# A change to a kernel

A Trainium2 kernel in Tile for eight cores. Each change is traced through the code before it is run; then its result is given, and at the end why.

## The inputs

From the reference program:

~~~python
D_MODEL = 2048
BATCH = 1
SEQ = 256
DEPTH = 2
HEAD_DIM = 128
A_WIDTH = D_MODEL // 2
A_GROUPS = A_WIDTH // 128
CHUNK = 128
B_HEADS = (D_MODEL // 2) // HEAD_DIM
B_WIDTH = B_HEADS * HEAD_DIM
DILATED_PAIRS = ((128, 1), (512, 4), (2048, 16))
ATT_BLOCK = 128
C_HEADS = D_MODEL // HEAD_DIM
C_WIDTH = C_HEADS * HEAD_DIM
D_FF = 4 * D_MODEL
N_EVEN = (DEPTH + 1) // 2
N_ODD = DEPTH // 2
RMS_EPS = 1e-6
LN_EPS = 1e-5
kernel_name = "hybrid_gmlp_dilated_stickbreak_trunk"
_drawn_inputs = setup_float32
def setup_float32(seed: int = 0) -> dict:
    key = jax.random.key(0)
    ks = jax.random.split(key, 16)
    f32 = jnp.float32
    def nrm(k, shape, scale):
        return jax.random.normal(k, shape, f32) * scale
    def gain(k, shape):
        return 1.0 + 0.02 * jax.random.normal(k, shape, f32)
    return {
        "x": jax.random.normal(ks[0], (BATCH, SEQ, D_MODEL), f32),
        "norm_pre_mix": gain(ks[1], (DEPTH, D_MODEL)),
        "norm_post_mix": gain(ks[2], (DEPTH, D_MODEL)),
        "norm_pre_ffn": gain(ks[3], (DEPTH, D_MODEL)),
        "norm_post_ffn": gain(ks[4], (DEPTH, D_MODEL)),
        "ab_w_in": nrm(ks[5], (N_EVEN, D_MODEL, 2 * A_WIDTH + 3 * B_WIDTH), D_MODEL ** -0.5),
        "sgu_ln_g": gain(ks[6], (N_EVEN, A_WIDTH)),
        "sgu_ln_b": nrm(ks[7], (N_EVEN, A_WIDTH), 0.02),
        "sgu_w": nrm(ks[8], (N_EVEN, A_GROUPS, CHUNK, CHUNK), CHUNK ** -0.5),
        "sgu_b": 1.0 + nrm(ks[9], (N_EVEN, A_GROUPS, CHUNK), 0.1),
        "ab_w_out": nrm(ks[10], (N_EVEN, A_WIDTH + B_WIDTH, D_MODEL), (A_WIDTH + B_WIDTH) ** -0.5),
        "sb_w_in": nrm(ks[11], (N_ODD, D_MODEL, 3 * C_WIDTH), D_MODEL ** -0.5),
        "sb_w_out": nrm(ks[12], (N_ODD, C_WIDTH, D_MODEL), C_WIDTH ** -0.5),
        "ffn_w1": nrm(ks[13], (DEPTH, D_MODEL, D_FF), D_MODEL ** -0.5),
        "ffn_w2": nrm(ks[14], (DEPTH, D_FF, D_MODEL), D_FF ** -0.5),
    }
def setup_float32(seed=0):
    import zlib
    import numpy as np
    out = dict(_drawn_inputs(seed))
    spreads = {}
    factors = {'norm_post_mix': 2.941,
     'norm_pre_ffn': 3.245,
     'norm_post_ffn': 10.363,
     'sgu_ln_g': 6.931,
     'sgu_ln_b': 7.124}
    for name, (base, spread) in spreads.items():
        noise = np.random.default_rng([zlib.crc32(name.encode()), seed]).standard_normal(out[name].shape)
        drawn = base * np.exp(spread * noise) if base else spread * noise
        out[name] = __import__('jax').numpy.asarray(drawn.astype(out[name].dtype))
    for name, factor in factors.items():
        out[name] = (out[name] * factor).astype(out[name].dtype)
    return out
def setup_inputs():
    return {k: jnp.asarray(v).astype(jnp.bfloat16) for k, v in setup_float32(0).items()}
~~~

## The kernel

This version passes the check below.

~~~python
import ml_dtypes
import numpy as np
import concourse.bass as bass
import concourse.tile as tile
from concourse import mybir
F32 = mybir.dt.float32
BF16 = mybir.dt.bfloat16
ALU = mybir.AluOpType
ACT = mybir.ActivationFunctionType
AX = mybir.AxisListType
G8 = [list(range(8))]
NEG = -1.0e30
SC = 128.0 ** -0.5
EIGHT = ("core_a", "core_b", "hbm")
def input_shard_spec():
    return {
        "ffn_w1": (None, None, EIGHT),
        "ffn_w2": (None, EIGHT, None),
        "sb_w_out": (None, EIGHT, None),
    }
def _constants():
    p = np.arange(128)
    zsel = np.zeros((128, 240), np.float32)
    zsel[p, 112 + p % 16] = 1.0
    gmean = (p[:, None] % 16 == p[None, :] % 16).astype(np.float32) / 2048.0
    ident = np.eye(128, dtype=np.float32)
    d = p[:, None] + 128 - np.arange(256)[None, :]
    cnt = ((d >= 0) & (d <= 128)).astype(np.int64) + ((d >= 0) & (d % 4 == 0)) + ((d >= 0) & (d % 16 == 0))
    lnc = np.where(cnt > 0, np.log(np.maximum(cnt, 1)), NEG).astype(np.float32)
    dist = np.maximum(d, 0).astype(np.float32)
    negu = np.where(p[:, None] >= p[None, :], -1.0, 0.0).astype(np.float32)
    negone = -np.ones((128, 128), np.float32)
    mneg = np.where(p[:, None] >= p[None, :], NEG, 0.0).astype(np.float32)
    tril_t = (p[:, None] <= p[None, :]).astype(np.float32)
    selln = np.zeros((128, 4), np.float32)
    selln[np.arange(32), np.arange(32) % 4] = 1.0 / 1024.0
    slopes = np.exp2(-(np.arange(8, dtype=np.float32) + 1.0)).astype(np.float32)
    return {
        "gm": gmean,
        "l0": np.concatenate([selln, lnc], axis=1),
        "b0": np.concatenate([ident, tril_t, dist], axis=1).astype(ml_dtypes.bfloat16),
        "b1": np.concatenate([zsel, mneg], axis=1).astype(ml_dtypes.bfloat16),
        "l1": np.concatenate([negu, negone], axis=1),
        "slp": slopes.reshape(8, 1),
    }
def kernel(tc, ins, outs):
    nc = tc.nc
    out = outs[0]
    cst = {n: nc.inline_tensor(np.ascontiguousarray(v), f"c_{n}") for n, v in _constants().items()}
    from contextlib import ExitStack
    es = ExitStack()
    with es:
        P = es.enter_context(tc.sbuf_pool(name="persist", bufs=1))
        W = es.enter_context(tc.sbuf_pool(name="work", bufs=2))
        PA = es.enter_context(tc.psum_pool(name="pacc", bufs=3))
        PT = es.enter_context(tc.psum_pool(name="patt", bufs=2))
        PY = es.enter_context(tc.psum_pool(name="pys", bufs=1))
        PP = es.enter_context(tc.psum_pool(name="ptp", bufs=1))
        PS = es.enter_context(tc.psum_pool(name="psm", bufs=1))
        dep_info = mybir.DependencyInfo(mybir.DependencyClass.Sync, mybir.DependencyReason.DATA)
        chain = []
        def wdma(o, i, depth=4, gate=None):
            d = nc.sync.dma_start(out=o, in_=i)
            if gate is not None:
                tc.add_manual_dep(d.ins, gate.ins.name, dep_info, reason="gate")
            if len(chain) >= depth:
                tc.add_manual_dep(d.ins, chain[-depth].ins.name, dep_info, reason="throttle")
            chain.append(d)
        xb = [P.tile([128, 256], BF16, name=f"xb{h}") for h in range(2)]
        x32 = [P.tile([128, 256], F32, name=f"x32{h}") for h in range(2)]
        gmt = P.tile([128, 128], F32, name="gmt")
        idft = P.tile([128, 128], F32, name="idft")
        cl0 = P.tile([128, 260], F32, name="cl0")
        cb0 = P.tile([128, 512], BF16, name="cb0")
        cb1 = P.tile([128, 368], BF16, name="cb1")
        cl1 = P.tile([128, 256], F32, name="cl1")
        slp = P.tile([128, 1], F32, name="slp")
        gm, idf = gmt[:], idft[:]
        selln, lnc = cl0[0:32, 0:4], cl0[:, 4:260]
        idb, trilt, dist = cb0[:, 0:128], cb0[:, 128:256], cb0[:, 256:512]
        zsel, mneg = cb1[:, 0:240], cb1[:, 240:368]
        negu, negone = cl1[:, 0:128], cl1[:, 128:256]
        gains = {}
        for nm in ("norm_pre_mix", "norm_post_mix", "norm_pre_ffn", "norm_post_ffn"):
            for l in range(2):
                gains[nm, l] = P.tile([128, 256], BF16, name=f"g_{nm}{l}")
        hrecv = [[P.tile([128, 128, 16], BF16, name=f"hr{h}{k}") for k in range(2)] for h in range(2)]
        yrecv = [[P.tile([128, 2048], BF16, name=f"yr{h}{k}") for k in range(2)] for h in range(2)]
        frecv = [P.tile([128, 2048], BF16, name=f"fr{h}") for h in range(2)]
        rst = P.tile([32, 128], F32, name="rst")
        lnr = P.tile([1, 256], BF16, name="lnr")
        bs = P.tile([1, 128], BF16, name="bs")
        wsg = P.tile([128, 128], BF16, name="wsg")
        epsr = P.tile([128, 1], F32, name="epsr")
        ones1 = P.tile([1, 128], BF16, name="ones1")
        cc = es.enter_context(tc.collective(
            replica_groups=G8,
            shared_outs=[t[:] for h in range(2) for k in range(2) for t in (hrecv[h][k], yrecv[h][k])]
            + [frecv[0][:], frecv[1][:], rst[:]],
            sems=32))
        sems = list(cc.sems)
        E = mybir.EngineType
        es.enter_context(tc.manual_schedule(engines={E.PE, E.Activation, E.DVE, E.SP}))
        x = ins["x"]
        def load_gain(eng, nm, l):
            v = ins[nm][l].rearrange("(j c) -> j c", j=8).unsqueeze(1).to_broadcast([8, 16, 256])
            eng.dma_start(out=gains[nm, l][:], in_=v)
        pid = nc.sync.partition_id()
        nc.gpsimd.dma_start(out=cb0[:], in_=cst["b0"][:, :])
        load_gain(nc.scalar, "norm_pre_mix", 0)
        nc.scalar.dma_start(out=gmt[:], in_=cst["gm"][:, :])
        for h in range(2):
            nc.sync.dma_start(out=xb[h][:],
                              in_=x[0][bass.ds(pid * 16 + 128 * h, 16), :].rearrange("t (j c) -> j t c", j=8))
        wv0 = ins["ab_w_in"][0].rearrange("(kt p) (s n) -> p kt s n", p=128, s=5)
        win = {}
        wo_src0 = ins["ab_w_out"][0].rearrange("(s q) n -> q s n", s=2)
        wslot = [P.tile([128, 2, 16, 128], BF16, name=f"mix0_{i}", tag=f"mix{i}") for i in range(3)]
        def load_win(nm, s, qs=(0, 1), gate=None):
            if nm not in win:
                win[nm] = wslot[len(win) // 2][:, len(win) % 2]
            t = win[nm]
            for q in qs:
                wdma(t[:, 8 * q:8 * q + 8, :], wv0[:, 8 * q:8 * q + 8, s, bass.ds(pid * 128, 128)], 3, gate)
        load_win("va", 1)
        load_win("u", 0, (0,))
        wo0 = []
        def load_rest(gate):
            load_win("u", 0, (1,), gate)
            nc.sync.dma_start(out=cl0[:], in_=cst["l0"][:, :])
            nc.sync.dma_start(out=slp[:], in_=cst["slp"][bass.ds(pid, 1), :].to_broadcast([128, 1]))
            load_win("q", 2)
            nc.sync.dma_start(out=wsg[:], in_=ins["sgu_w"][0][bass.ds(pid, 1)].rearrange("o i j -> (o i) j"))
            nc.sync.dma_start(out=lnr[:, 0:128], in_=ins["sgu_ln_g"][0:1, bass.ds(pid * 128, 128)])
            nc.sync.dma_start(out=lnr[:, 128:256], in_=ins["sgu_ln_b"][0:1, bass.ds(pid * 128, 128)])
            nc.sync.dma_start(out=bs[:], in_=ins["sgu_b"][0][bass.ds(pid, 1), :])
            load_win("k", 3)
            load_win("vb", 4)
            for n in range(4):
                t = P.tile([128, 2, 512], BF16, name=f"wo{n}", tag=f"wo{n}")
                wdma(t[:], wo_src0[bass.ds(pid * 128, 128), :, 512 * n:512 * n + 512])
                wo0.append(t)
            nc.sync.dma_start(out=cb1[:], in_=cst["b1"][:, :])
            load_gain(nc.sync, "norm_post_mix", 0)
            load_gain(nc.sync, "norm_pre_ffn", 0)
        class Ffn:
            def __init__(self, l, pieces, depth):
                self.l, self.pieces, self.depth, self.i = l, pieces, depth, 0
                self.w1, self.w2, self.hid, self.part, self.last = [], [], {}, {}, {}
                self.s1 = ins["ffn_w1"][l].rearrange("(kt p) n -> p kt n", p=128)
                self.s2 = ins["ffn_w2"][l].rearrange("(kt p) n -> p kt n", p=128)
            def feed(self, n, gate=None):
                for _ in range(n):
                    c, q = divmod(self.i, self.pieces)
                    if c < 4:
                        if q == 0:
                            self.w1.append(P.tile([128, 16, 256], BF16, name=f"w1_{self.l}{c}", tag=f"w1_{c}"))
                        m = 16 // self.pieces
                        wdma(self.w1[c][:, m * q:m * q + m, :], self.s1[:, m * q:m * q + m, 256 * c:256 * c + 256],
                             self.depth, gate)
                    else:
                        c -= 4
                        if q == 0:
                            self.w2.append(P.tile([128, 8, 512], BF16, name=f"w2_{self.l}{c}", tag=f"w2_{c}"))
                        m = 8 // self.pieces
                        wdma(self.w2[c][:, m * q:m * q + m, :], self.s2[:, m * q:m * q + m, 512 * c:512 * c + 512],
                             self.depth, gate)
                    gate = None
                    self.i += 1
            def up(self, h, hsrc, c, hooks={}):
                if c == 0:
                    self.hid[h] = W.tile([128, 8, 128], BF16, name=f"hid{h}", bufs=1)
                hid = self.hid[h]
                ps = PA.tile([128, 512], F32, name="acc")
                for f in range(2):
                    for kt in range(16):
                        nc.tensor.matmul(ps[:, 128 * f:128 * f + 128], lhsT=self.w1[c][:, kt, 128 * f:128 * f + 128],
                                         rhs=hsrc[:, :, kt], start=(kt == 0), stop=(kt == 15))
                        hooks.get((2 * c + f, kt), lambda: None)()
                    if f == 1:
                        rl = W.tile([128, 256], F32, name="rl")
                        nc.scalar.activation(rl[:], ps[:, 0:256], ACT.Relu)
                        nc.vector.tensor_tensor(hid[:, 2 * c:2 * c + 2, :].rearrange("p a b -> p (a b)"),
                                                rl[:], rl[:], ALU.mult)
                    hooks.get(2 * c + f, lambda: None)()
            def down(self, h, **kw):
                return Reduce(h, [self.hid[h][:, i, :] for i in range(8)], self.w2, 1, **kw)
        def warm(n):
            ps = PA.tile([128, 512], F32, name="acc")
            for _ in range(n):
                nc.tensor.matmul(ps[:], lhsT=idb, rhs=cb0[:], start=True, stop=True)
        def rstd(ss, n):
            ps = PS.tile([128, n], F32, name="ps")
            nc.tensor.matmul(ps[:], lhsT=gm, rhs=ss, start=True, stop=True)
            r = W.tile([128, n], F32, name="rr")
            nc.scalar.activation(r[:], ps[:], ACT.Ln, bias=epsr[:])
            nc.scalar.activation(r[:], r[:], ACT.Exp, scale=-0.5)
            return r
        def sumsq(src, ss):
            junk = W.tile([128, 256], F32, name="junk")
            nc.scalar.activation(junk[:], src, ACT.Square, accum_out=ss)
        def scale_h(h, r, gain):
            hb = W.tile([128, 256], BF16, name="hb")
            nc.vector.scalar_tensor_tensor(hb[:], x32[h][:], r, gain[:], ALU.mult, ALU.mult)
            return hb
        def flip(hb):
            tp = PP.tile([128, 256], BF16, name="tp")
            for c in range(2):
                nc.tensor.transpose(tp[:, 128 * c:128 * c + 128], hb[:, 128 * c:128 * c + 128], idb)
            return tp
        def send_h(tp, dst):
            snd = W.tile([128, 256], BF16, name="snd")
            last = nc.vector.tensor_copy(snd[:].rearrange("p (t j a) -> p a j t", a=2, j=8),
                                  tp[:].rearrange("p (a j t) -> p a j t", a=2, j=8))
            sem = sems.pop(0)
            cc.remote_dma_broadcast_einops(
                dst[:].rearrange("p (r t) k -> p r (t k)", r=8), snd[:], remote_sem=sem, repeat="R p c -> S p R c")
            cc.wait_inc(sem, 16, acquire=[dst[:]])
            return last
        class Norm:
            def __init__(self, red, gpost, gpre=None, dst=None):
                self.h, self.recv, self.gpost, self.gpre, self.dst = red.h, red.recv, gpost, gpre, dst
                self.dve = red.dve
            def s1(self):
                h = self.h
                if self.dve:
                    y = self.recv[:].rearrange("p (r c) -> p r c", r=8)
                    t = W.tile([128, 4, 256], F32, name="ysum", bufs=1)
                    for n in (4, 2, 1):
                        src = y if n == 4 else t
                        nc.vector.tensor_tensor(t[:, 0:n, :], src[:, 0:n, :], src[:, n:2 * n, :], ALU.add)
                    ys = t[:, 0, :]
                else:
                    ys = PY.tile([128, 256], F32, name="ys")
                for j in range(0 if self.dve else 8):
                    nc.tensor.matmul(ys[:], lhsT=zsel[:, 112 - 16 * j:240 - 16 * j],
                                     rhs=self.recv[:, 256 * j:256 * j + 256], start=(j == 0), stop=(j == 7))
                self.ss = xss[h]
                self.yg = W.tile([128, 256], F32, name="yg")
                if self.gpre is None:
                    sumsq(ys[:], self.ss[:, 0:1])
                nc.vector.tensor_tensor(self.yg[:], ys[:], self.gpost[:], ALU.mult)
                if self.gpre is not None:
                    sumsq(ys[:], self.ss[:, 0:1])
                    jv = W.tile([128, 256], F32, name="jv")
                    nc.vector.scalar_tensor_tensor(jv[:], x32[h][:], 2.0, self.yg[:], ALU.mult, ALU.mult,
                                                   accum_out=self.ss[:, 2:3])
                    sumsq(self.yg[:], self.ss[:, 1:2])
            def s2(self):
                self.s2a()
                if self.gpre is not None:
                    self.s2b()
            def s2a(self, mid=lambda: None):
                h = self.h
                n = 1 if self.gpre is None else 4
                ps = PS.tile([128, n], F32, name="ps")
                nc.tensor.matmul(ps[:], lhsT=gm, rhs=self.ss[:, 0:n], start=True, stop=True)
                mid()
                r = W.tile([128, 1], F32, name="rr")
                nc.scalar.activation(r[:], ps[:, 0:1], ACT.Ln, bias=epsr[:])
                nc.scalar.activation(r[:], r[:], ACT.Exp, scale=-0.5)
                if n == 1:
                    xo = W.tile([128, 256], BF16, name="xo")
                    nc.vector.scalar_tensor_tensor(xo[:], self.yg[:], r[:], x32[h][:], ALU.mult, ALU.add)
                    self.fin(xo)
                    return
                m = W.tile([128, 4], F32, name="ms")
                nc.vector.tensor_copy(m[:], ps[:])
                na = W.tile([128, 1], F32, name="na")
                nc.vector.tensor_scalar_mul(na[:], m[:, 3:4], -1.0)
                self.ae = W.tile([128, 1], F32, name="ae")
                nc.vector.tensor_scalar_add(self.ae[:], m[:, 3:4], 1e-6)
                v = W.tile([128, 1], F32, name="mv")
                nc.vector.scalar_tensor_tensor(v[:], m[:, 1:2], r[:], m[:, 2:3], ALU.mult, ALU.add)
                nc.vector.scalar_tensor_tensor(v[:], v[:], r[:], na[:], ALU.mult, ALU.max)
                nc.vector.scalar_tensor_tensor(x32[h][:], self.yg[:], r[:], x32[h][:], ALU.mult, ALU.add)
                self.r, self.v = r, v
            def s2b(self):
                h, r, v = self.h, self.r, self.v
                r2 = W.tile([128, 1], F32, name="r2")
                nc.scalar.activation(r2[:], v[:], ACT.Ln, bias=self.ae[:])
                nc.scalar.activation(r2[:], r2[:], ACT.Exp, scale=-0.5)
                self.hb = scale_h(h, r2[:], self.gpre)
            def s4(self):
                self.s4t()
                self.s4c()
                self.s5()
            def s4t(self):
                self.tp = flip(self.hb)
            def s4c(self):
                self.sent = send_h(self.tp, self.dst)
            def s5(self):
                xss[self.h] = W.tile([128, 4], F32, name=f"ss{self.h}")
                sumsq(x32[self.h][:], xss[self.h][:, 3:4])
            def fin(self, xo):
                h = self.h
                np_ = 1 + h
                w = 2048 // np_
                for i in range(np_):
                    sem = sems.pop(0)
                    dst = frecv[h][:, w * i:w * i + w]
                    cc.remote_dma_broadcast_einops(dst, xo[128 // np_ * i:128 // np_ * (i + 1), :], remote_sem=sem,
                                                   repeat="R (j t) c -> S (R t) (j c)", sizes={"t": 16})
                    cc.wait_inc(sem, 16, acquire=[dst])
                    eng = nc.scalar if i else nc.sync
                    eng.dma_start(out=out[0][128 * h:128 * h + 128, w * i:w * i + w], in_=dst)
        class Reduce:
            def __init__(self, h, lhs, wchunks, k, widths=(512, 512, 512, 512), pieces=(2, 2), evac="avav", hooks={},
                         defer=(), dve=False):
                self.dve = dve
                self.recv, self.sends, self.evacs, self.h, self.k = yrecv[h][k], [], [], h, k
                self.part = W.tile([128, 2048], BF16, name=f"part{h}", bufs=1)
                nk = len(lhs)
                ends = [sum(pieces[:i + 1]) for i in range(len(pieces))]
                col = done = 0
                for idx, w in enumerate(widths):
                    n, off = divmod(col, 512)
                    ps = PA.tile([128, 512], F32, name="acc")
                    for i in range(nk):
                        nc.tensor.matmul(ps[:, 0:w], lhsT=lhs[i], rhs=wchunks[n][:, i, off:off + w],
                                         start=(i == 0), stop=(i == nk - 1))
                        hooks.get((8 + n, i), lambda: None)()
                    o = self.part[:, col:col + w]
                    self.evacs.append((nc.scalar.copy if evac[idx] == "a" else nc.vector.tensor_copy)(o, ps[:, 0:w]))
                    col += w
                    if idx + 1 in ends:
                        self.sends.append((done, col))
                        if len(self.sends) - 1 not in defer:
                            self.send(len(self.sends) - 1)
                        done = col
                    if off + w == 512:
                        hooks.get(8 + n, lambda: None)()
            def send(self, i):
                a, b = self.sends[i]
                sem = sems.pop(0)
                if self.dve:
                    dst = self.recv[a // 16:b // 16, :].rearrange("p (r c) -> p r c", r=8)
                    cc.remote_dma_broadcast_einops(dst, self.part[:, a:b], remote_sem=sem,
                                                   rearrange="R (S t) (j c) -> S (j t) R c", sizes={"t": 16, "c": 256})
                else:
                    dst = self.recv[:, a:b]
                    cc.remote_dma_broadcast_einops(dst, self.part[:, a:b], remote_sem=sem,
                                                   rearrange="R (S t) c -> S (R t) c")
                cc.wait_inc(sem, 16, acquire=[dst])
        nc.vector.memset(epsr[:], 1e-6)
        nc.vector.memset(ones1[:], 1.0)
        xss = [W.tile([128, 4], F32, name=f"ss{h}") for h in range(2)]
        nc.vector.tensor_copy(idf, idb)
        nc.scalar.preload_act_table_set("natural_log_exp_and_others")
        warm(2)
        r0 = []
        for h in range(2):
            if h == 0:
                sumsq(xb[h][:], xss[h][:, 3:4])
            else:
                jv = W.tile([128, 256], F32, name="jv")
                nc.vector.scalar_tensor_tensor(jv[:], xb[h][:], 1.0, xb[h][:], ALU.mult, ALU.mult,
                                               accum_out=xss[h][:, 3:4])
            r0.append(rstd(xss[h][:, 3:4], 1))
        hs = [hrecv[0][0], hrecv[1][0]]
        for h in range(2):
            hb = W.tile([128, 256], BF16, name="hb")
            nc.vector.scalar_tensor_tensor(hb[:], xb[h][:], r0[h][:], gains["norm_pre_mix", 0][:], ALU.mult, ALU.mult)
            gate = send_h(flip(hb), hs[h])
            warm(1 + 5 * h)
        for h in range(2):
            nc.vector.tensor_copy(x32[h][:], xb[h][:])
        load_rest(gate)
        def block(w, tok, ps=None, qs=(0, 1), split=True):
            if ps is None:
                ps = PA.tile([128, 512], F32, name="acc")
            order = [(q, h) for q in range(2) for h in range(2)] if split else [(q, h) for h in range(2) for q in range(2)]
            for i, (q, h) in enumerate(order):
                if q not in qs:
                    continue
                for kt in range(8 * q, 8 * q + 8):
                    a, b = hs[h][:, :, kt], w[:, kt, :]
                    nc.tensor.matmul(ps[:, 128 * h:128 * h + 128], lhsT=a if tok else b, rhs=b if tok else a,
                                     start=(i == 0 and kt == 0), stop=(kt == 15), skip_group_check=True)
            return ps
        ps = block(win["va"], True, split=False)
        vg = P.tile([128, 2, 128], F32, name="vg")
        st = P.tile([128, 4], F32, name="st")
        for h in range(2):
            nc.scalar.activation(vg[:, h, :], ps[:, 128 * h:128 * h + 128], ACT.Gelu, accum_out=st[:, 2 * h:2 * h + 1])
            jk = W.tile([128, 128], F32, name="jk")
            nc.scalar.activation(jk[:], vg[:, h, :], ACT.Square, accum_out=st[:, 2 * h + 1:2 * h + 2])
        psu = block(win["u"], False, qs=(0,))
        pst = PS.tile([4, 128], F32, name="ps")
        nc.tensor.matmul(pst[:], lhsT=st[:], rhs=idf, start=True, stop=True)
        stT = P.tile([4, 128], F32, name="stT")
        nc.vector.tensor_copy(stT[:], pst[:])
        sem = sems.pop(0)
        cc.remote_dma_broadcast_einops(rst[:], stT[:], remote_sem=sem, repeat="R p c -> S (R p) c")
        cc.wait_inc(sem, 16, acquire=[rst[:]])
        block(win["u"], False, psu, qs=(1,))
        ug = P.tile([128, 256], F32, name="ug")
        nc.scalar.activation(ug[:], psu[:, 0:256], ACT.Gelu)
        nc.scalar.preload_act_table_set("natural_log_exp_and_others")
        bias = P.tile([128, 256], F32, name="bias")
        nslp = P.tile([128, 1], F32, name="nslp")
        nc.vector.tensor_scalar_mul(nslp[:], slp[:], -1.0)
        nc.vector.scalar_tensor_tensor(bias[:], dist, nslp[:], lnc, ALU.mult, ALU.add)
        ps = block(win["q"], False)
        qT = P.tile([128, 256], BF16, name="qT")
        nc.vector.tensor_copy(qT[:], ps[:, 0:256])
        wt = P.tile([128, 128], BF16, name="wt")
        tpw = PP.tile([128, 256], BF16, name="tp")
        nc.tensor.transpose(tpw[:, 0:128], wsg[:], idb)
        nc.vector.tensor_tensor(wt[:], tpw[:, 0:128], trilt, ALU.mult)
        lnw = PY.tile([128, 256], F32, name="ys")
        nc.tensor.matmul(lnw[:], lhsT=ones1[:], rhs=lnr[:], start=True, stop=True)
        psl = PS.tile([128, 4], F32, name="ps")
        nc.tensor.matmul(psl[:], lhsT=rst[:], rhs=selln, start=True, stop=True)
        lst = P.tile([128, 2, 2], F32, name="lst")
        nc.vector.tensor_copy(lst[:].rearrange("p a b -> p (a b)"), psl[:])
        var = P.tile([128, 2], F32, name="var")
        nc.vector.tensor_tensor(var[:], lst[:, :, 0], lst[:, :, 0], ALU.mult)
        nc.vector.tensor_tensor(var[:], lst[:, :, 1], var[:], ALU.subtract)
        nc.vector.tensor_scalar(var[:], var[:], 0.0, 1e-5, ALU.max, ALU.add)
        nc.scalar.activation(var[:], var[:], ACT.Ln)
        nc.scalar.activation(var[:], var[:], ACT.Exp, scale=-0.5)
        vn = P.tile([128, 2, 128], F32, name="vn")
        vb16 = P.tile([128, 2, 128], BF16, name="vb16")
        for h in range(2):
            nc.vector.scalar_tensor_tensor(vn[:, h, :], vg[:, h, :], lst[:, h, 0:1], lnw[:, 0:128], ALU.subtract, ALU.mult)
            nc.vector.scalar_tensor_tensor(vb16[:, h, :], vn[:, h, :], var[:, h:h + 1], lnw[:, 128:256], ALU.mult, ALU.add)
        ps = block(win["k"], False)
        kT = P.tile([128, 256], BF16, name="kT")
        nc.vector.tensor_copy(kT[:], ps[:, 0:256])
        mix = PA.tile([128, 512], F32, name="acc")
        aT = P.tile([128, 256], BF16, name="aT")
        for h in range(2):
            o = mix[:, 128 * h:128 * h + 128]
            nc.tensor.matmul(o, lhsT=vb16[:, h, :], rhs=wt[:], start=True, stop=False)
            nc.tensor.matmul(o, lhsT=ones1[:], rhs=bs[:], start=False, stop=True)
        sps = []
        for h in range(2):
            nk = 128 * (h + 1)
            sp = PT.tile([128, 512], F32, name="att")
            nc.tensor.matmul(sp[:, 0:nk], lhsT=qT[:, 128 * h:128 * h + 128], rhs=kT[:, 0:nk], start=True, stop=True)
            sps.append(sp)
        psv = [PA.tile([128, 512], F32, name="acc") for _ in range(2)]
        def vb_part(h, qs):
            for kt in [8 * q + i for q in qs for i in range(8)]:
                nc.tensor.matmul(psv[h][:, 0:128], lhsT=hs[h][:, :, kt], rhs=win["vb"][:, kt, :],
                                 start=(kt == 0), stop=(kt == 15))
        vb_part(0, (0,))
        vb_part(1, (0,))
        vb_part(0, (1,))
        vv = P.tile([128, 256], BF16, name="vv")
        oT = P.tile([128, 256], BF16, name="oT")
        class Soft:
            def __init__(self, h):
                self.h, self.nk = h, 128 * (h + 1)
            def max_(self):
                h, nk = self.h, self.nk
                s = W.tile([128, 256], F32, name="s")
                nc.vector.scalar_tensor_tensor(s[:, 0:nk], sps[h][:, 0:nk], SC, bias[:, 256 - nk:256], ALU.mult, ALU.add)
                nm = W.tile([128, 1], F32, name="nm")
                nc.vector.tensor_reduce(nm[:], s[:, 0:nk], AX.X, ALU.max, negate=True)
                self.s, self.nm = s, nm
            def exp_(self):
                nk, s, nm = self.nk, self.s, self.nm
                self.den = W.tile([128, 1], F32, name="den")
                self.e = W.tile([128, 256], F32, name="e")
                nc.scalar.activation(self.e[:, 0:nk], s[:, 0:nk], ACT.Exp, bias=nm[:], accum_out=self.den[:])
            def div_(self):
                nk = self.nk
                rd = W.tile([128, 1], F32, name="rd")
                nc.vector.reciprocal(rd[:], self.den[:])
                self.pb = pb = W.tile([128, 256], BF16, name="pb")
                nc.vector.tensor_scalar_mul(pb[:, 0:nk], self.e[:, 0:nk], rd[:])
            def tp_(self):
                pb = self.pb
                self.tp = PP.tile([128, 256], BF16, name="tp")
                for b in range(self.h + 1):
                    nc.tensor.transpose(self.tp[:, 128 * b:128 * b + 128], pb[:, 128 * b:128 * b + 128], idb)
            def pt_(self, copy):
                nk = self.nk
                self.pt = W.tile([128, 256], BF16, name="pt")
                copy(self.pt[:, 0:nk], self.tp[:, 0:nk])
            def pv_(self, copy):
                h, pt = self.h, self.pt
                po = PT.tile([128, 512], F32, name="att")
                for b in range(h + 1):
                    nc.tensor.matmul(po[:, 0:128], lhsT=vv[:, 128 * b:128 * b + 128], rhs=pt[:, 128 * b:128 * b + 128],
                                     start=(b == 0), stop=(b == h))
                copy(oT[:, 128 * h:128 * h + 128], po[:, 0:128])
        def mid(red, l, kind):
            h = red.h
            if kind == "mix":
                return Norm(red, gains["norm_post_mix", l], gains["norm_pre_ffn", l], hrecv[h][1])
            return Norm(red, gains["norm_post_ffn", l], gains["norm_pre_mix", l + 1], hrecv[h][0])
        HALF = (512, 512, 512, 256, 256)
        fA, fB = Soft(0), Soft(1)
        fA.max_()
        fA.exp_()
        nc.vector.tensor_tensor(aT[:], mix[:, 0:256], ug[:], ALU.mult)
        fA.div_()
        fA.tp_()
        nc.scalar.copy(vv[:, 0:128], psv[0][:, 0:128])
        fA.pt_(nc.vector.tensor_copy)
        vb_part(1, (1,))
        fA.pv_(nc.scalar.copy)
        nc.scalar.copy(vv[:, 128:256], psv[1][:, 0:128])
        fB.max_()
        ffn0 = Ffn(0, 4, 4)
        ffn0.feed(1)
        lhs = [[aT[:, 128 * h:128 * h + 128], oT[:, 128 * h:128 * h + 128]] for h in range(2)]
        yA = Reduce(0, lhs[0], wo0, 0, HALF, (1, 1, 1, 2), "avava", {8: fB.exp_})
        ffn0.feed(8, yA.evacs[2])
        fB.div_()
        nA = mid(yA, 0, "mix")
        nA.s1()
        fB.tp_()
        fB.pt_(nc.scalar.copy)
        nA.s2a(lambda: fB.pv_(nc.vector.tensor_copy))
        nA.s2b()
        yB = Reduce(1, lhs[1], wo0, 0, (512,) * 4, (4,), "aaaa", {10: nA.s4t}, (0,))
        nB = mid(yB, 0, "mix")
        nA.s4c()
        yB.send(0)
        ffn0.feed(7, yB.evacs[-1])
        nA.s5()
        warm(9)
        qkv = []
        def load_late():
            for nm, l in (("norm_post_ffn", 0), ("norm_pre_mix", 1), ("norm_post_mix", 1), ("norm_pre_ffn", 1),
                          ("norm_post_ffn", 1)):
                load_gain(nc.sync, nm, l)
            nc.sync.dma_start(out=cl1[:], in_=cst["l1"][:, :])
            sbw = ins["sb_w_in"][0].rearrange("(kt p) (s n) -> p kt s n", p=128, s=3)
            for s in range(3):
                t = P.tile([128, 16, 256], BF16, name=f"qkv{s}", tag=f"mix{s}")
                for q in range(4):
                    wdma(t[:, 4 * q:4 * q + 4, :], sbw[:, 4 * q:4 * q + 4, s, bass.ds(pid * 256, 256)], 3)
                qkv.append(t)
        hk = {(1, 8): nB.s1, (2, 15): nB.s2, (5, 3): nB.s4}
        for c in range(4):
            ffn0.up(0, nA.dst, c, hk)
        ffn0.feed(16, nB.sent)
        load_late()
        for c in range(3):
            ffn0.up(1, nB.dst, c)
        yA = ffn0.down(0)
        wo1 = []
        sbo = ins["sb_w_out"][0].rearrange("(s p) n -> p s n", p=128)
        for n in range(4):
            t = P.tile([128, 2, 512], BF16, name=f"wo1{n}", tag=f"wo{n}")
            wdma(t[:], sbo[:, :, 512 * n:512 * n + 512], 3)
            wo1.append(t)
        nA = mid(yA, 0, "ffn")
        hk = {(8, 0): nA.s1, (8, 6): nA.s2, 9: nA.s4}
        ffn0.up(1, nB.dst, 3, hk)
        yB = ffn0.down(1, widths=HALF, pieces=(2, 1, 2), evac="avava", hooks=hk)
        ffn1 = Ffn(1, 4, 3)
        ffn1.feed(9)
        nB = mid(yB, 0, "ffn")
        q1, k1, v1 = {}, {}, {}
        def col_half(h, s, hd, ps):
            for kt in range(16):
                nc.tensor.matmul(ps[:, 128 * hd:128 * hd + 128], lhsT=qkv[s][:, kt, 128 * hd:128 * hd + 128],
                                 rhs=hrecv[h][0][:, :, kt], start=(kt == 0), stop=(kt == 15))
        def qk_half(h, mid_hook=None):
            ps = PA.tile([128, 512], F32, name="acc")
            for hd in range(2):
                col_half(h, 0, hd, ps)
            q1[h] = P.tile([128, 256], BF16, name=f"q1{h}")
            nc.vector.tensor_scalar_mul(q1[h][:], ps[:, 0:256], SC)
            ps = PA.tile([128, 512], F32, name="acc")
            col_half(h, 1, 0, ps)
            if mid_hook:
                mid_hook()
            col_half(h, 1, 1, ps)
            k1[h] = P.tile([128, 256], BF16, name=f"k1{h}")
            nc.scalar.copy(k1[h][:], ps[:, 0:256])
        def v_part(h, kts, ps=None):
            if ps is None:
                ps = PA.tile([128, 512], F32, name="acc")
            for kt in kts:
                nc.tensor.matmul(ps[:, 0:256], lhsT=hrecv[h][0][:, :, kt], rhs=qkv[2][:, kt, :],
                                 start=(kt == 0), stop=(kt == 15))
            return ps
        def v_copy(h, ps):
            v1[h] = P.tile([128, 256], BF16, name=f"v1{h}")
            nc.vector.tensor_copy(v1[h][:], ps[:, 0:256])
        class Stick:
            def __init__(self, h):
                self.h = h
                self.blocks = [h] if h == 0 else [1, 0]
            def z_(self):
                h = self.h
                self.z, self.sp, self.w = {}, {}, {}
                for b in self.blocks:
                    z = self.z[b] = PT.tile([128, 512], F32, name="att")
                    for hd in range(2):
                        o = z[:, 128 * hd:128 * hd + 128]
                        nc.tensor.matmul(o, lhsT=k1[b][:, 128 * hd:128 * hd + 128],
                                         rhs=q1[h][:, 128 * hd:128 * hd + 128],
                                         start=(hd == 0), stop=(b != h), skip_group_check=True)
                        if b == h:
                            nc.tensor.matmul(o, lhsT=idb, rhs=mneg, start=False, stop=True, skip_group_check=True)
                self.e = {}
                for b in self.blocks:
                    a = W.tile([128, 256], F32, name=f"sa{b}", bufs=1)
                    nc.scalar.activation(a[:], self.z[b][:, 0:256], ACT.Abs)
                    self.e[b] = a
            def e_(self):
                e = self.e
                for b in self.blocks:
                    nc.scalar.activation(e[b][:], e[b][:], ACT.Exp, scale=-1.0)
            def ln_(self):
                e = self.e
                for b in self.blocks:
                    nc.scalar.activation(e[b][:], e[b][:], ACT.Ln, bias=1.0)
            def sp_(self, blocks=None):
                e = self.e
                for b in blocks or self.blocks:
                    self.sp[b] = W.tile([128, 256], F32, name=f"ssp{b}", bufs=1)
                    nc.vector.scalar_tensor_tensor(self.sp[b][:], self.z[b][:, 0:256], 0.0, e[b][:], ALU.max, ALU.add)
            def u_(self):
                h = self.h
                for b in self.blocks:
                    o = self.z[b][:, 0:256]
                    if b != h:
                        nc.tensor.matmul(o, lhsT=negone, rhs=self.sp[h][:], start=False, stop=False,
                                         skip_group_check=True)
                    nc.tensor.matmul(o, lhsT=negu, rhs=self.sp[b][:], start=False, stop=True, skip_group_check=True)
                    self.w[b] = W.tile([128, 256], BF16, name=f"sw{b}", bufs=1)
                    nc.scalar.activation(self.w[b][:], o, ACT.Exp)
            def pv_(self):
                h = self.h
                po = PA.tile([128, 512], F32, name="acc")
                nb = len(self.blocks)
                for i, b in enumerate(self.blocks):
                    for hd in range(2):
                        nc.tensor.matmul(po[:, 128 * hd:128 * hd + 128], lhsT=v1[b][:, 128 * hd:128 * hd + 128],
                                         rhs=self.w[b][:, 128 * hd:128 * hd + 128],
                                         start=(i == 0 and hd == 0), stop=(i == nb - 1), skip_group_check=True)
                o1 = P.tile([128, 256], BF16, name=f"o1{h}")
                nc.scalar.copy(o1[:], po[:, 0:256])
                self.o = [o1[:, 0:128], o1[:, 128:256]]
        def warm_y(n):
            ps = PY.tile([128, 256], F32, name="ys")
            for _ in range(n):
                nc.tensor.matmul(ps[:], lhsT=idb, rhs=cb0[:, 0:256], start=True, stop=True)
        sA, sB = Stick(0), Stick(1)
        qk_half(0, nB.s1)
        ps = v_part(0, range(6))
        sA.z_()
        nB.s2a()
        sA.e_()
        sA.ln_()
        v_part(0, range(6, 16), ps)
        sA.sp_()
        nB.s2b()
        v_copy(0, ps)
        warm_y(2)
        sA.u_()
        warm_y(2)
        nB.s4t()
        nB.s4c()
        ffn1.feed(1, nB.sent)
        warm_y(2)
        sA.pv_()
        warm_y(3)
        yA = Reduce(0, sA.o, wo1, 0, HALF, (2, 1, 2), "avava")
        nB.s5()
        ffn1.feed(7, yA.evacs[-1])
        nA = mid(yA, 1, "mix")
        qk_half(1, nA.s1)
        ps = v_part(1, range(3))
        nA.s2a()
        sB.z_()
        v_part(1, range(3, 8), ps)
        nA.s2b()
        sB.e_()
        v_part(1, range(8, 16), ps)
        nA.s4t()
        sB.ln_()
        nA.s4c()
        ffn1.feed(6, nA.sent)
        sB.sp_([1, 0])
        v_copy(1, ps)
        warm_y(6)
        sB.u_()
        ffn1.up(0, nA.dst, 0, {0: sB.pv_})
        nA.s5()
        yB = Reduce(1, sB.o, wo1, 0, dve=True)
        ffn1.feed(9, yB.evacs[-1])
        nB = mid(yB, 1, "mix")
        hk = {4: nB.s1, 7: nB.s2a, (8, 3): nB.s2b, (9, 0): nB.s4}
        for c in range(1, 4):
            ffn1.up(0, nA.dst, c, hk)
        yA = ffn1.down(0, pieces=(4,), hooks=hk, dve=True)
        nA = Norm(yA, gains["norm_post_ffn", 1])
        hk = {2: nA.s1, 5: nA.s2}
        for c in range(4):
            ffn1.up(1, nB.dst, c, hk)
        yB = ffn1.down(1, widths=(512, 512, 512, 384, 128), pieces=(2, 1, 1, 1), evac="avava")
        nB = Norm(yB, gains["norm_post_ffn", 1])
        nB.s1()
        nB.s2()
~~~

## The check

Each version is built for the chip and then run in the instruction-level simulator with its race detector on. The run must end, and the outputs must be finite and agree with the reference within bounds. A version can fail by a data race, a semaphore race, a deadlock, NaN or inf, wrong values, a read of memory that it has not written, or a refusal by the build. The simulator fills memory that was never written with NaN and refuses most reads of bytes that still belong to an earlier tile. Tile gives a tile its slot at its first write; tiles of one tag take their slots in the order in which the code first writes them, while other ready work may be reordered; a deadlock over slots is found when the kernel is built.

## Change 1, to the kernel above

~~~diff
--- before.py
+++ after.py
@@ -97,7 +97,7 @@
             replica_groups=G8,
             shared_outs=[t[:] for h in range(2) for k in range(2) for t in (hrecv[h][k], yrecv[h][k])]
             + [frecv[0][:], frecv[1][:], rst[:]],
-            sems=32))
+            sems=33))
         sems = list(cc.sems)
         E = mybir.EngineType
         es.enter_context(tc.manual_schedule(engines={E.PE, E.Activation, E.DVE, E.SP}))
@@ -109,9 +109,9 @@
         nc.gpsimd.dma_start(out=cb0[:], in_=cst["b0"][:, :])
         load_gain(nc.scalar, "norm_pre_mix", 0)
         nc.scalar.dma_start(out=gmt[:], in_=cst["gm"][:, :])
-        for h in range(2):
-            nc.sync.dma_start(out=xb[h][:],
-                              in_=x[0][bass.ds(pid * 16 + 128 * h, 16), :].rearrange("t (j c) -> j t c", j=8))
+        pid_a = nc.scalar.partition_id()
+        for h, eng, p in ((0, nc.sync, pid), (1, nc.scalar, pid_a)):
+            eng.dma_start(out=xb[h][:], in_=x[0][bass.ds(p * 16 + 128 * h, 16), :].rearrange("t (j c) -> j t c", j=8))
         wv0 = ins["ab_w_in"][0].rearrange("(kt p) (s n) -> p kt s n", p=128, s=5)
         win = {}
         wo_src0 = ins["ab_w_out"][0].rearrange("(s q) n -> q s n", s=2)
@@ -123,14 +123,13 @@
             for q in qs:
                 wdma(t[:, 8 * q:8 * q + 8, :], wv0[:, 8 * q:8 * q + 8, s, bass.ds(pid * 128, 128)], 3, gate)
         load_win("va", 1)
-        load_win("u", 0, (0,))
+        nc.sync.dma_start(out=cl0[:], in_=cst["l0"][:, :])
+        nc.sync.dma_start(out=slp[:], in_=cst["slp"][bass.ds(pid, 1), :].to_broadcast([128, 1]))
+        nc.sync.dma_start(out=wsg[:], in_=ins["sgu_w"][0][bass.ds(pid, 1)].rearrange("o i j -> (o i) j"))
         wo0 = []
         def load_rest(gate):
-            load_win("u", 0, (1,), gate)
-            nc.sync.dma_start(out=cl0[:], in_=cst["l0"][:, :])
-            nc.sync.dma_start(out=slp[:], in_=cst["slp"][bass.ds(pid, 1), :].to_broadcast([128, 1]))
+            load_win("u", 0, (0, 1), gate)
             load_win("q", 2)
-            nc.sync.dma_start(out=wsg[:], in_=ins["sgu_w"][0][bass.ds(pid, 1)].rearrange("o i j -> (o i) j"))
             nc.sync.dma_start(out=lnr[:, 0:128], in_=ins["sgu_ln_g"][0:1, bass.ds(pid * 128, 128)])
             nc.sync.dma_start(out=lnr[:, 128:256], in_=ins["sgu_ln_b"][0:1, bass.ds(pid * 128, 128)])
             nc.sync.dma_start(out=bs[:], in_=ins["sgu_b"][0][bass.ds(pid, 1), :])
@@ -334,6 +333,7 @@
                 a, b = self.sends[i]
                 sem = sems.pop(0)
                 if self.dve:
+                    assert a % 512 == 0 and b % 512 == 0
                     dst = self.recv[a // 16:b // 16, :].rearrange("p (r c) -> p r c", r=8)
                     cc.remote_dma_broadcast_einops(dst, self.part[:, a:b], remote_sem=sem,
                                                    rearrange="R (S t) (j c) -> S (j t) R c", sizes={"t": 16, "c": 256})
@@ -347,7 +347,6 @@
         xss = [W.tile([128, 4], F32, name=f"ss{h}") for h in range(2)]
         nc.vector.tensor_copy(idf, idb)
         nc.scalar.preload_act_table_set("natural_log_exp_and_others")
-        warm(2)
         r0 = []
         for h in range(2):
             if h == 0:
@@ -362,7 +361,7 @@
             hb = W.tile([128, 256], BF16, name="hb")
             nc.vector.scalar_tensor_tensor(hb[:], xb[h][:], r0[h][:], gains["norm_pre_mix", 0][:], ALU.mult, ALU.mult)
             gate = send_h(flip(hb), hs[h])
-            warm(1 + 5 * h)
+            warm(1 + 3 * h)
         for h in range(2):
             nc.vector.tensor_copy(x32[h][:], xb[h][:])
         load_rest(gate)
@@ -506,7 +505,6 @@
         nc.scalar.copy(vv[:, 128:256], psv[1][:, 0:128])
         fB.max_()
         ffn0 = Ffn(0, 4, 4)
-        ffn0.feed(1)
         lhs = [[aT[:, 128 * h:128 * h + 128], oT[:, 128 * h:128 * h + 128]] for h in range(2)]
         yA = Reduce(0, lhs[0], wo0, 0, HALF, (1, 1, 1, 2), "avava", {8: fB.exp_})
         ffn0.feed(8, yA.evacs[2])
@@ -525,25 +523,33 @@
         nA.s5()
         warm(9)
         qkv = []
-        def load_late():
+        def load_late(part, gate=None):
+            if part == 1:
+                for i in range(2, 12):
+                    s, q = divmod(i, 4)
+                    if q == 0:
+                        qkv.append(P.tile([128, 16, 256], BF16, name=f"qkv{s}", tag=f"mix{s}"))
+                    wdma(qkv[s][:, 4 * q:4 * q + 4, :], sbw[:, 4 * q:4 * q + 4, s, bass.ds(pid * 256, 256)], 3, gate)
+                    gate = None
+                return
             for nm, l in (("norm_post_ffn", 0), ("norm_pre_mix", 1), ("norm_post_mix", 1), ("norm_pre_ffn", 1),
                           ("norm_post_ffn", 1)):
                 load_gain(nc.sync, nm, l)
             nc.sync.dma_start(out=cl1[:], in_=cst["l1"][:, :])
-            sbw = ins["sb_w_in"][0].rearrange("(kt p) (s n) -> p kt s n", p=128, s=3)
-            for s in range(3):
-                t = P.tile([128, 16, 256], BF16, name=f"qkv{s}", tag=f"mix{s}")
-                for q in range(4):
-                    wdma(t[:, 4 * q:4 * q + 4, :], sbw[:, 4 * q:4 * q + 4, s, bass.ds(pid * 256, 256)], 3)
-                qkv.append(t)
+            qkv.append(P.tile([128, 16, 256], BF16, name="qkv0", tag="mix0"))
+            for q in range(2):
+                wdma(qkv[0][:, 4 * q:4 * q + 4, :], sbw[:, 4 * q:4 * q + 4, 0, bass.ds(pid * 256, 256)], 3)
+        sbw = ins["sb_w_in"][0].rearrange("(kt p) (s n) -> p kt s n", p=128, s=3)
         hk = {(1, 8): nB.s1, (2, 15): nB.s2, (5, 3): nB.s4}
         for c in range(4):
             ffn0.up(0, nA.dst, c, hk)
-        ffn0.feed(16, nB.sent)
-        load_late()
+        ffn0.feed(2)
+        ffn0.feed(14, nB.sent)
+        load_late(0)
         for c in range(3):
             ffn0.up(1, nB.dst, c)
-        yA = ffn0.down(0)
+        yA = ffn0.down(0, widths=HALF, pieces=(2, 1, 2), evac="avava", dve=True)
+        load_late(1, yA.evacs[-1])
         wo1 = []
         sbo = ins["sb_w_out"][0].rearrange("(s p) n -> p s n", p=128)
         for n in range(4):
@@ -551,7 +557,7 @@
             wdma(t[:], sbo[:, :, 512 * n:512 * n + 512], 3)
             wo1.append(t)
         nA = mid(yA, 0, "ffn")
-        hk = {(8, 0): nA.s1, (8, 6): nA.s2, 9: nA.s4}
+        hk = {7: nA.s1, (9, 4): nA.s2, (10, 6): nA.s4}
         ffn0.up(1, nB.dst, 3, hk)
         yB = ffn0.down(1, widths=HALF, pieces=(2, 1, 2), evac="avava", hooks=hk)
         ffn1 = Ffn(1, 4, 3)
~~~

### Trace

1. Hunks in order.
 - `sems=33`: the semaphore pool grows by one.
 - xb loads: `xb[1]` moves to the scalar queue with `pid_a`.
 - Early loads: `cl0`, `slp`, `wsg` leave `load_rest`; both halves of `win["u"]` go in, gated.
 - `Reduce.send`: an assert on a and b.
 - `warm(2)` is removed; `warm(1 + 5 * h)` becomes `warm(1 + 3 * h)` (PA tag "acc").
 - `ffn0.feed(1)` before the first `Reduce` is removed (tags w1_*, w2_*).
 - `load_late` is split into parts 0 and 1 (tags mix0..2); `feed(16, nB.sent)` becomes `feed(2)` and `feed(14, nB.sent)`; `down(0)` takes HALF, pieces (2, 1, 2) and dve.
 - Hooks become `{7: nA.s1, (9, 4): nA.s2, (10, 6): nA.s4}`.

2. Does 33 match the pops? `send_h` start 2, `rst` 1 (3); yA four pieces (7); nA.s4 (8); yB one (9); nB.s4 (10); `ffn0.down(0)` now three (13); nA.s4 (14); `down(1)` three (17); nB.s4 (18); layer 1 yA three (21); nA.s4 (22); yB two (24); nB.s4 (25); `ffn1.down(0)` one (26); nA.fin one (27); `ffn1.down(1)` four (31); nB.fin two (33). The pool is used exactly. Before, `down(0)` popped two, giving 32, which agrees.

3. xb loads. `p` is `pid` for sync and `pid_a` for scalar, so each queue uses its own engine's register value. Rows `p * 16 + 128 * h` are the same as before. `xb[1]` is written once and read by the DVE multiply under its own name. Closed by `eng.dma_start(out=xb[h][:], ...)`.

4. Early loads. Does `u` keep its slot? `win` holds only "va" when `load_win("u", 0, (0, 1), gate)` runs, so `wslot[0][:, 1]`; q, k and vb then take the same places as before. Both halves are gated on the DVE copy returned by `send_h`, which precedes `load_rest(gate)` in code. `block(win["u"], ...)` comes after `load_rest`. `cl0`, `slp` and `wsg` are written earlier than before, into their own tiles. No fault here.

5. Warm changes. `warm` allocates an "acc" tile that nothing reads, with start=True. Fewer of its matmuls leave no reader without data. `tensor_copy(idf, idb)` still waits for `cb0`. Closed.

6. Removed `ffn0.feed(1)`. Question: do the remaining feeds deliver every piece before its reader? `Ffn(0, 4, 4)` has pieces=4, so i = 0..15 are w1 (c = i//4, four kt each, m = 4) and i = 16..31 are w2 (m = 2). 32 pieces are required.
 - Before the change: 1 + 8 + 7 = 16 ahead of `ffn0.up(0, ...)`, then 16, in all 32.
 - After: `ffn0.feed(8, yA.evacs[2])` gives i = 0..7; `ffn0.feed(7, yB.evacs[-1])` is untouched and gives i = 8..14. At i = 12, `divmod(12, 4)` = (3, 0) appends `w1[3]`; i = 13 and 14 write kt 4..7 and 8..11. i stands at 15.
 - i = 15 would write `w1[3][:, 12:16, :]`. It is still outstanding when the loop `for c in range(4): ffn0.up(0, nA.dst, c, hk)` is traced.

7. First trip c = 0 reads `w1[0]`, all four pieces present. Trips c = 1 and 2 are served by i = 4..11. Last trip c = 3, f = 0: `lhsT=self.w1[c][:, kt, 128 * f:128 * f + 128]` for kt = 0..11 reads written bytes; kt = 12 reads `w1[3][:, 12, 0:128]`. Is there any earlier writer? Tag `w1_3` first occurs with this tile, since `Ffn(1, ...)` comes later, and P is a one-buffer pool in which only those two tiles use the tag. No hook in `hk` feeds. The next feed is `ffn0.feed(2)`, placed after the whole loop. In code order the write follows the read, so the tracker sees at most a write-after-read: that DMA waits for the matmul, and not the reverse. PE reads bytes that nothing has written, on every schedule.

8. Does the second feed cover the rest? `feed(2)` takes i = 15 and 16, `feed(14, nB.sent)` takes i = 17..30. Total 8 + 7 + 2 + 14 = 31. i = 31 would be w2 chunk 3, q = 3, `w2[3][:, 6:8, :]`; it is never issued. `ffn0.down(0)` reads `wchunks[n][:, i, off:off + w]` for n = 3 and i = 6, 7, also unwritten. This is a second instance, met later. The count disagrees with the passing 32 and is not made up anywhere: the later feeds belong to `ffn1`.

9. Does an index error come first? `w1[3]` was appended at i = 12 and `w2[3]` at i = 28, so both lists are long enough and the build has no visible cause to stop. No wait hangs on the missing DMA, because a read with no earlier writer has nothing to wait for.

10. `down(0)` with dve. Pieces give (0, 1024), (1024, 1536), (1536, 2048); the assert holds. Destinations are partitions 0:64, 64:96, 96:128, and `(j t)` with t = 16, c = 256 gives 64, 32, 32 rows. `s1` adds r in halves 4, 2, 1 in `ysum`, reading partitions that the three `acquire=[dst]` waits cover. Sound.

11. `load_late`. `sbw` is assigned before either call. Part 0 writes qkv0 q = 0, 1; part 1 runs i = 2..11, (0,2), (0,3), (1,0) ... (2,3), appending at q = 0 for s = 1, 2. All twelve pieces are present. The gate `yA.evacs[-1]` needs w2 feeds issued earlier on SP, so there is no cycle.

12. Hooks. `up(1, ..., 3, hk)` reaches key 7 at f = 1; `down(1)` reaches (9, 4) and (10, 6) once each, as n = 1 and 2 occur once in HALF. `s1`, `s2`, `s4` run in that order. Sound.

13. Ranking. The first fault met is the read of `w1[3][:, 12:16, :]` by the c = 3 matmuls of `ffn0.up(0, ...)`, ahead of its load; the missing `w2[3][:, 6:8, :]` follows. Both are certain and neither depends on timing. The simulator's fill there is NaN, but the cause and first event is a read of memory never written. The forecast is a failure by such a read.

Verdict before the run: it reads memory that it has not written, or goes out of bounds (chance of passing: 2 in 100).

### Result

The version read memory that it had not written, or went out of bounds.

~~~text
concourse.bass_interp.WorkerFailure: Worker process crashed during simulation: 1 (exit code 1), 2 (exit code 1), 3 (exit code 1), 4 (exit code 1), 5 (exit code 1), 6 (exit code 1), 7 (exit code 1), 8 (exit code 1)
Worker 1 raised RuntimeError: Attempt to read data for sbuf tensor w1_03_614 (id: 107) accessed memory that's uninitialized
(The other workers' errors are in this exception's `raised`, and on stderr.)
~~~

## Trying a fix

Steps 6 to 8 found this fault. The message's `w1_03` is layer 0, chunk 3, where piece i = 15 is missing. A repair must supply a 32nd piece before `ffn0.up(0, ...)`; giving it to the `yA.evacs[2]` feed restores later feeds' boundaries and mends `w2[3]` too.

~~~diff
--- before.py
+++ after.py
@@ -508,5 +508,5 @@
         lhs = [[aT[:, 128 * h:128 * h + 128], oT[:, 128 * h:128 * h + 128]] for h in range(2)]
         yA = Reduce(0, lhs[0], wo0, 0, HALF, (1, 1, 1, 2), "avava", {8: fB.exp_})
-        ffn0.feed(8, yA.evacs[2])
+        ffn0.feed(9, yA.evacs[2])
         fB.div_()
         nA = mid(yA, 0, "mix")
~~~

The feeds become 9 + 7 + 2 + 14 = 32: all sixteen w1 pieces precede `ffn0.up(0, ...)`, and `w2[3][:, 6:8, :]` is issued before `ffn0.down(0)`. The first piece now waits for `yA.evacs[2]`, which needs no w1 data, so no cycle appears, and no tile is added. The remaining risk is a second fault hidden by this read, in the reshaped `down(0)`, the split `load_late` or the 33 semaphores; their counts agree, so it weighs little. Chance of passing: 90 in 100.

The patched version passed the check.

The run confirms that the patched version passes the check; it was not run on a chip. The patch cures the fault: pieces 15 and 31 are now issued before their readers. No hunk is undone, and piece 0 keeps the gate on `yA.evacs[2]` that the change gave it. `ffn0.feed(2)`, moved ahead of the loop as `ffn0.feed(3)`, would also close both counts. The 32nd piece need not itself stand before `ffn0.up(0, ...)`: piece 15 must be issued before that loop's c = 3 matmuls, and piece 31 before `ffn0.down(0)`. No hunk was tested alone.

## Why change 1 failed

Tile takes its data dependencies from code order: of the writes to the bytes it reads, a read waits for those that stand before it and not for a later one, and a load written after its reader waits for that reader. So every piece must be issued ahead of the line that reads it. Before the change, the removed `ffn0.feed(1)` issued piece 0, so the feeds of 8 and 7 after it ended with piece 15, the sixteenth `w1` piece, ahead of the loop.

A chip would be harmed as well: by the code nothing puts those weights in SBUF before the matmuls, so they would multiply leftover bytes. Not run on a chip.

The trace in hindsight. Step 6 decided it, by counting the pieces issued ahead of the loop; step 7 placed the c = 3 read ahead of `ffn0.feed(2)`. Both hold on a recount.

The second fault of step 8, `w2[3][:, 6:8, :]` never issued, is real in the printed code. The run stopped earlier, so no run shows it; the patched version does not have it, since its total is 32.

Step 2's recount gives 33 pops. The patched version, with `sems=33`, the dve `down(0)`, the split `load_late` and the new hooks untouched, passed, which bears out steps 2 and 10 to 12 for the check.

To carry over. When one call of a counted feeder is removed or regrouped, add up the pieces issued before each reader in code order and the total at the end; a piece issued after its reader is ordered behind the read.
